# A change to a kernel

A Trainium2 kernel in Tile for eight cores. Each change is traced through the code before it is run; then its result is given, and at the end why.

## The inputs

From the reference program:

~~~python
D_MODEL = 1024
BATCH = 1
SEQ = 256
DEPTH = 2
HEAD_DIM = 64
ROT_DIM = HEAD_DIM // 4
ROPE_THETA = 500000.0
QBLK = 128
DILATED_GROUPS = ((128, 1), (512, 4), (2048, 16))
A_HEADS_PER_GROUP = 2
A_HEADS = A_HEADS_PER_GROUP * len(DILATED_GROUPS)
B_HEADS = 4
IDX_HEADS = 4
IDX_DIM = 64
DSA_TOPK = 256
C_HEADS = 4
D_HEADS = 4
N_BRANCH = 4
D_FF = 2816
LN_EPS = 1e-5
DEEPNORM_ALPHA = (2 * DEPTH) ** 0.25
DEEPNORM_BETA = (8 * DEPTH) ** -0.25
A_QKV_W = 3 * A_HEADS * HEAD_DIM
B_QKV_W = 3 * B_HEADS * HEAD_DIM
IDX_Q_W = IDX_HEADS * IDX_DIM
IDX_K_W = IDX_DIM
IDX_W_W = IDX_HEADS
C_QKV_W = 3 * C_HEADS * HEAD_DIM
D_QKV_W = 3 * D_HEADS * HEAD_DIM
FG_W = D_HEADS
GATE_W = N_BRANCH * D_MODEL
OFF_B = A_QKV_W
OFF_IQ = OFF_B + B_QKV_W
OFF_IK = OFF_IQ + IDX_Q_W
OFF_IW = OFF_IK + IDX_K_W
OFF_C = OFF_IW + IDX_W_W
OFF_D = OFF_C + C_QKV_W
OFF_FG = OFF_D + D_QKV_W
OFF_GATE = OFF_FG + FG_W
N_IN = OFF_GATE + GATE_W
F32 = jnp.float32
~~~

The reference program's inputs, by name, type and shape, before any split over the cores:

~~~text
x: bfloat16 [1, 256, 1024]
c: bfloat16 [1, 1024]
ada_w: bfloat16 [2, 1024, 9216]
ada_b: bfloat16 [2, 9216]
ln_g: bfloat16 [2, 3, 1024]
ln_b: bfloat16 [2, 3, 1024]
ffn_w_in: bfloat16 [2, 2, 1024, 5632]
ffn_w_out: bfloat16 [2, 2, 2816, 1024]
mix_w_in: bfloat16 [2, 1024, 7880]
mix_b_gate: bfloat16 [2, 4096]
mix_b_forget: bfloat16 [2, 4]
mix_w_branch: bfloat16 [2, 896, 1024]
mix_w_out: bfloat16 [2, 1024, 1024]
~~~

## The kernel

This version passes the check below. Parts that the changes do not touch are left out, as marked.

~~~python
import numpy as np
import ml_dtypes
from concourse import bass, mybir
BF = mybir.dt.bfloat16
F32 = mybir.dt.float32
ALU = mybir.AluOpType
ACT = mybir.ActivationFunctionType
AX = mybir.AxisListType
GROUPS = [list(range(8))]
ALPHA = 4.0 ** 0.25
EPS = 1e-5
NEG = -1e30
# ... lines 13 to 17 left out
def _consts():
    bf = ml_dtypes.bfloat16
    p = np.arange(128)
    ident = np.eye(128, dtype=np.float32)
    mask_a = np.zeros((8, 64, 3, 256), np.float32)
    mask_q = np.zeros((8, 128, 256), np.float32)
    mask_c = np.zeros((8, 128, 2, 128), np.float32)
    k = np.arange(256)
    for r in range(8):
# ... lines 27 to 29 left out
        for g, dil in enumerate((1, 4, 16)):
# ... lines 31 to 33 left out
        mask_q[r] = np.where(k[None, :] <= tq[:, None], 0.0, NEG)
# ... lines 35 to 46 left out
    for r in range(8):
        for t in range(2):
            for sl in range(7):
                blk = (4 * r if r < 7 else 26) + sl
                rot = blk < 12 or 18 <= blk < 26
                rope[r, :, t, :, sl] = table(t) if sl < 4 and rot else plain
            ropei[r, :, :, 4 + t] = table(t)
        for sl in range(4):
            ropei[r, :, :, sl] = table(r % 2)
# ... lines 56 to 61 left out
    return dict(ident=ident.astype(bf), identf=ident, mask_a=mask_a.astype(bf), mask_q=mask_q.astype(bf),
                mask_c=mask_c.astype(bf), rope=rope, ropei=ropei, ntri=ntri.astype(bf), u=u)
def kernel(tc, ins, outs):
    nc = tc.nc
    V, S, G, T = nc.vector, nc.scalar, nc.gpsimd, nc.tensor
    out = outs[0]
    pid = nc.partition_id()
    half = pid % 2
    hd = pid // 2
    sub = hd % 2
    jj = pid // 4
    C = {n: nc.inline_tensor(a, name=f"cst_{n}") for n, a in _consts().items()}
    with tc.sbuf_pool(name="const", bufs=1) as cp, tc.sbuf_pool(name="wts", bufs=1) as wp, \
            tc.sbuf_pool(name="act", bufs=1) as ap, tc.sbuf_pool(name="work", bufs=2) as wk, \
            tc.psum_pool(name="ps", bufs=1) as pp:
        def psum(shape, dt=F32):
            return pp.tile(shape, dt, tag="bank", name="bank", bufs=6)
        c8 = cp.tile([8, 128], BF, name="c8")
        nc.sync.dma_start(out=c8[:], in_=ins["c"][0, :].rearrange("(a b) -> a b", a=8))
        ident = cp.tile([128, 128], BF, name="ident")
        nc.scalar.dma_start(out=ident[:], in_=C["ident"][:, :])
        xt = cp.tile([128, 2, 1024], BF, name="xt", tag="xl")
        nc.scalar.dma_start(out=xt[:], in_=ins["x"][0].rearrange("(t p) f -> p t f", p=128))
        ada_parts = [(0, 0, 384), (0, 3072, 768), (1, 0, 384), (1, 3072, 768)]
        ada_t = []
        for i, (l, off, n) in enumerate(ada_parts):
            t = wp.tile([128, 8, n], BF, name=f"ada{i}", tag=f"ada{i % 2}")
            ada_t.append(t)
        gate_on = [None]
        def ld(out, in_):
            d = nc.sync.dma_start(out=out, in_=in_)
            if gate_on[0] is not None:
                tc.add_manual_dep(d.ins, gate_on[0].ins.name,
                                  mybir.DependencyInfo(mybir.DependencyClass.Sync, mybir.DependencyReason.DATA),
                                  reason="keep the DMA rings clear for exchanges")
        def load_ada(i):
            l, off, n = ada_parts[i]
            ld(
# ... lines 100 to 117 stand in the diff
                Wt["in", l, f] = wp.tile([128, 8, 2, FH], BF, name=f"win{l}{f}", tag="win", bufs=2)
            t = Wt["in", l, f]
            for u in us:
                ld(
                    out=t[:, :, u, :],
                    in_=ins["ffn_w_in"][l, f, :, bass.ds(pid * FH + u * 2816, FH)].rearrange("(k p) n -> p k n", p=128))
        def load_ffn_out(l, f):
            t = wp.tile([128, 3, 1024], BF, name=f"wout{l}{f}", tag="wout", bufs=2)
            ld(
                out=t[:, 0:2, :],
                in_=ins["ffn_w_out"][l, f, bass.ds(pid * FH, 256), :].rearrange("(k p) n -> p k n", p=128))
            ld(out=t[0:96, 2, :], in_=ins["ffn_w_out"][l, f, bass.ds(pid * FH + 256, 96), :])
            Wt["out", l, f] = t
        def load_wq(l):
            t = wp.tile([128, 8, QC], BF, name=f"wq{l}", tag="wq", bufs=1)
# ... lines 133 to 138 stand in the diff
        def load_wg(l):
            t = wp.tile([128, 8, 4, 128], BF, name=f"wg{l}", tag="wg", bufs=1)
            for i in range(4):
                ld(
                    out=t[:, :, i, :],
                    in_=ins["mix_w_in"][l, :, bass.ds(pid * 128 + (OFF_GATE + i * 1024), 128)].rearrange("(k p) n -> p k n", p=128))
            Wt["g", l] = t
        def load_wb(l):
            t = wp.tile([64, 14, 128], BF, name=f"wb{l}", tag="wb", bufs=1)
            ld(out=t[:], in_=ins["mix_w_branch"][l, :, bass.ds(pid * 128, 128)].rearrange("(h p) n -> p h n", p=64))
            Wt["b", l] = t
        def load_wo(l):
# ... lines 151 to 156 stand in the diff
        mask_c = cp.tile([128, 2, 128], BF, name="mask_c")
        rope = cp.tile([128, 2, 2, 7, 16], F32, name="rope")
        ropei = cp.tile([128, 2, 6, 16], F32, name="ropei")
        ntri = cp.tile([128, 2, 128], BF, name="ntri")
        um = cp.tile([128, 2, 256], F32, name="um")
        bfr = cp.tile([128, 8], BF, name="bfr")
# ... lines 163 to 171 stand in the diff
            ld(out=um[:], in_=C["u"][:, :, :])
        lastg = []
        def load_c3():
# ... lines 175 to 180 stand in the diff
        csb = cp.tile([8, 128], BF, name="csb")
        V.tensor_tensor(out=csb[:], in0=c8[:], in1=ce[:], op=ALU.mult)
        pc = psum([128, 8], BF)
        T.transpose(out=pc[:], in_=csb[:], identity=ident[0:8, 0:8])
        condT = cp.tile([128, 8], BF, name="condT")
# ... lines 186 to 230 stand in the diff
            for j in range(nt):
# ... lines 232 to 350 stand in the diff
                for k in range(8):
# ... lines 352 to 379 stand in the diff
                r1 = ap.tile([128, 7, 16], F32, name="r1", bufs=2)
                r2 = ap.tile([128, 7, 2, 8], F32, name="r2", bufs=2)
                V.tensor_tensor(out=r1[:, 0:nb], in0=sv[:, :, 0:16], in1=tab[:, 0], op=ALU.mult)
                rot = sv[:, :, 0:16].rearrange("p b (h i) -> p b h i", h=2)[:, :, ::-1, :]
                V.tensor_tensor(out=r2[:, 0:nb], in0=rot, in1=tab[:, 1].rearrange("p b (h i) -> p b h i", h=2), op=ALU.mult)
                V.tensor_tensor(out=dst[:, :, 0:16], in0=r1[:, 0:nb], in1=r2[:, 0:nb].rearrange("p b h i -> p b (h i)"), op=ALU.add)
            pI = psum([128, 512])
            uh = bass.ds(half * 128, 128)
            for k in range(8):
                T.matmul(pI[:, 0:256], u[:, k, uh], wi[:, k, 0:256], start=k == 0, stop=k == 7)
            for k in range(8):
                T.matmul(pI[:, 384:388], u[:, k, uh], wi[:, k, 320:324], start=k == 0, stop=k == 7)
            for t in range(2):
                for k in range(8):
                    T.matmul(pI[:, 256 + 64 * t:320 + 64 * t], u[:, k, t * 128:t * 128 + 128], wi[:, k, 256:320], start=k == 0, stop=k == 7)
            gI = ap.tile([128, 6, 64], BF, name="gI")
            rotate(gI[:], pI[:, 0:384], ropei[:], 6)
            wq4 = ap.tile([128, 4], F32, name="wq4")
            V.tensor_copy(out=wq4[:], in_=pI[:, 384:388])
            pj = ap.tile([128, 2, QC], BF, name="pj")
            pa = ap.tile([128, 2, 8, QC], BF, name="pa")
            def project(t):
                pq = psum([128, 512])
# ... lines 403 to 407 left out
            pT = psum([128, 4, 128], BF)
            for i in range(2):
                T.transpose(out=pT[:, i, :], in_=gI[:, 2 * i:2 * i + 2, :].rearrange("p h d -> p (h d)"), identity=ident[:])
            for i in range(2):
                for lo in (0, 64):
                    T.transpose(out=pT[lo:lo + 64, 2 + i, :], in_=gI[:, 4 + i, :], identity=ident[:])
# ... lines 414 to 416 left out
            for t in range(2):
                allgather(pa[:, t], pj[:, t], "R p c -> S p R c")
            P = pa[:].rearrange("p t r c -> p t (r c)")
            pi = []
            for lo in (0, 64):
                ps = psum([128, 2, 256])
                for i in range(2):
                    T.matmul(ps[:, i, :], qkI[lo:lo + 64, i, :], qkI[lo:lo + 64, 2:4, :].rearrange("p t k -> p (t k)"), start=True, stop=True)
                pi.append(ps)
            r4 = ap.tile([128, 2, 2, 256], F32, name="r4")
            for i in range(2):
                S.activation(out=r4[:, i], in_=pi[i][:], func=ACT.Relu)
            sc = ap.tile([128, 256], F32, name="sc")
            prev = mask_q
            for h in (0, 2, 1, 3):
                V.scalar_tensor_tensor(out=sc[:], in0=r4[:, h % 2, h // 2, :], scalar=wq4[:, h:h + 1], in1=prev[:], op0=ALU.mult, op1=ALU.add)
                prev = sc
            m8 = ap.tile([128, 8], F32, name="m8", bufs=2)
            def top8():
                m8 = ap.tile([128, 8], F32, name="m8", bufs=2)
                V.max(out=m8[:], in_=sc[:])
                V.match_replace(out=sc[:], in_to_replace=m8[:], in_values=sc[:], imm_value=-3e38)
            eg = ap.tile([128, 4, 256], F32, name="eg")
            for i in range(4):
                pg = psum([128, 256])
                for k in range(8):
                    T.matmul(pg[:], wg[:, k, i, :], u[:, k, :], start=k == 0, stop=k == 7)
                S.activation(out=eg[:, i, :], in_=pg[:], func=ACT.Tanh, scale=0.5, bias=bgo[:, l * 4 + i:l * 4 + i + 1])
            S.preload_act_table_set("natural_log_exp_and_others")
# ... lines 446 to 453 left out
            g3, g1 = (pid // 6) * 260, ((pid + 4) // 6) * 260
# ... lines 455 to 461 left out
            def blk(t, off):
                return Pf[:, bass.ds(off + t * TS, 64)]
            fcol = ap.tile([128, 2], F32, name="fcol")
            gate_on[0] = V.tensor_scalar(out=fcol[:], in0=P[:, :, 7 * QC + 448:7 * QC + 452][:, :, bass.ds(hd, 1)].rearrange("p t c -> p (t c)"),
                                         scalar1=bfr[:, l * 4:l * 4 + 4][:, bass.ds(hd, 1)], scalar2=None, op0=ALU.add)
            loads()
            wb, wo = Wt["b", l], Wt["o", l]
            pQ = psum([64, 6, 128], BF)
            for i, off in enumerate((qB, qC, qD, *qA)):
                T.transpose(out=pQ[:, i, :], in_=Pf[:, bass.ds(off + half * TS, 64)], identity=ident[:])
            qT = ap.tile([64, 6, 128], BF, name="qT")
            S.activation(out=qT[:], in_=pQ[:], func=ACT.Copy, scale=0.125)
            kT = ap.tile([64, 6, 256], BF, name="kT")
            for b, offs in enumerate(((kB, kC, kD), kA)):
# ... lines 476 to 483 left out
            ys = wk.tile([64, 320], BF, name="ys", bufs=1)
            yb = wk.tile([64, 128], BF, name="yb", bufs=1)
            def stick_scores(stop):
                ps = psum([128, 2, 128])
# ... lines 488 to 490 left out
                return ps
            pC = stick_scores(True)
            qs = bass.ds(sub * 64, 64)
            pA = pp.tile([128, 4, 256], F32, tag="bankA", name="bankA")
            for g in range(3):
                T.matmul(pA[0:64, g, :], qT[:, 3 + g, qs], kT[:, 3 + g, :], start=True, stop=False)
                T.matmul(pA[0:64, g, :], ident[0:64, 0:64], mask_a[:, g, :], start=False, stop=True)
            pC2 = stick_scores(False)
            pB = psum([128, 256])
            T.matmul(pB[:], qT[:, 0, :], kT[:, 0, :], start=True, stop=False)
            T.matmul(pB[:], ident[:], mask_q[:], start=False, stop=False)
            pD = psum([128, 256])
            T.matmul(pD[:], qT[:, 2, :], kT[:, 2, :], start=True, stop=False)
            T.matmul(pD[:], ident[:], mask_q[:], start=False, stop=False)
            ca = ap.tile([128, 2, 128], F32, name="ca")
            fa = ap.tile([128, 2], F32, name="fa")
            S.activation(out=fa[:], in_=fcol[:], func=ACT.Abs)
            S.activation(out=ca[:], in_=pC[:], func=ACT.Abs)
            S.activation(out=fa[:], in_=fa[:], func=ACT.Exp, scale=-1.0)
            S.activation(out=ca[:], in_=ca[:], func=ACT.Exp, scale=-1.0)
            S.activation(out=fa[:], in_=fa[:], func=ACT.Ln, bias=1.0)
            S.activation(out=ca[:], in_=ca[:], func=ACT.Ln, bias=1.0)
            V.tensor_scalar(out=fcol[:], in0=fcol[:], scalar1=-1.0, scalar2=0.0, op0=ALU.mult, op1=ALU.max)
            top8()
            fb = ap.tile([128, 2, 128], F32, name="fb")
            nax = wk.tile([64, 1], F32, name="nax")
            V.tensor_reduce(out=nax[:], in_=pA[0:64, 0:3, :].rearrange("p g k -> p (g k)"), axis=AX.X, op=ALU.max, negate=True)
            for t in range(2):
                V.tensor_scalar(out=fb[:, t, :], in0=onesf[:], scalar1=fa[:, t:t + 1], scalar2=fcol[:, t:t + 1], op0=ALU.mult, op1=ALU.add)
            T.matmul(pD[:], fb[:, 0, :], um[:, 0, :], start=False, stop=False)
            T.matmul(pD[:, 128:256], fb[:, 1, :], um[:, 1, 128:256], start=False, stop=True)
            eA = wk.tile([64, 768], BF, name="eA", bufs=1)
            sA = wk.tile([64, 1], F32, name="sA")
            S.activation(out=eA[:], in_=pA[0:64, 0:3, :].rearrange("p g k -> p (g k)"), func=ACT.Exp, bias=nax[:], accum_out=sA[:])
            spm = ap.tile([128, 2, 128], BF, name="spm")
            V.scalar_tensor_tensor(out=spm[:], in0=pC[:], scalar=0.0, in1=ca[:], op0=ALU.max, op1=ALU.add)
# ... lines 527 to 529 left out
            S.activation(out=aC[:], in_=pC2[:], func=ACT.Exp)
            pO = psum([128, 128])
            for t in range(2):
                T.matmul(pO[0:64, :], blk(t, vC), aC[:, t, :], start=t == 0, stop=t == 1)
            S.activation(out=ys[:, 128:256], in_=pO[0:64, :], func=ACT.Copy)
            top8()
            ndx = wk.tile([128, 1], F32, name="ndx")
            V.tensor_reduce(out=ndx[:], in_=pD[:], axis=AX.X, op=ALU.max, negate=True)
            eD = wk.tile([128, 256], BF, name="eD", bufs=1)
            sD = wk.tile([128, 1], F32, name="sD")
            S.activation(out=eD[:], in_=pD[:], func=ACT.Exp, bias=ndx[:], accum_out=sD[:])
            V.reciprocal(out=sA[:], in_=sA[:])
            top8()
            V.tensor_scalar(out=eA[:], in0=eA[:], scalar1=sA[:], scalar2=None, op0=ALU.mult)
            pPT = psum([128, 6, 64], BF)
            for i in range(6):
                T.transpose(out=pPT[:, i, :], in_=eA[:, i * 128:i * 128 + 128], identity=ident[0:64, 0:64])
            aA = ap.tile([128, 6, 64], BF, name="aA")
            S.activation(out=aA[:], in_=pPT[:], func=ACT.Copy)
            V.reciprocal(out=sD[:], in_=sD[:])
            V.tensor_scalar(out=eD[:], in0=eD[:], scalar1=sD[:], scalar2=None, op0=ALU.mult)
            pO2 = psum([128, 128])
            for i in range(6):
                T.matmul(pO2[0:64, 0:64], blk(i % 2, vA[i // 2]), aA[:, i, :], start=i == 0, stop=i == 5)
            S.activation(out=ys[:, 256:320], in_=pO2[0:64, 0:64], func=ACT.Copy)
            pPT = psum([128, 2, 128], BF)
            for t in range(2):
                T.transpose(out=pPT[:, t, :], in_=eD[:, t * 128:t * 128 + 128], identity=ident[:])
            aD = ap.tile([128, 2, 128], BF, name="aD")
            S.activation(out=aD[:], in_=pPT[:], func=ACT.Copy)
            pO = psum([128, 128])
# ... lines 561 to 564 left out
            V.tensor_scalar(out=pen[:], in0=sc[:], scalar1=-2e38, scalar2=NEG, op0=ALU.is_ge, op1=ALU.mult)
            V.tensor_copy(out=ys[:, 0:128], in_=pO[0:64, :])
            yg = wk.tile([64, 8, 320], BF, name="yg", bufs=1)
            allgather(yg[:], ys[:], "R p f -> S p R f")
            T.matmul(pB[:], ident[:], pen[:], start=False, stop=True)
            nbx = wk.tile([128, 1], F32, name="nbx")
            V.tensor_reduce(out=nbx[:], in_=pB[:], axis=AX.X, op=ALU.max, negate=True)
            eB = wk.tile([128, 256], BF, name="eB", bufs=1)
            sB = wk.tile([128, 1], F32, name="sB")
            S.activation(out=eB[:], in_=pB[:], func=ACT.Exp, bias=nbx[:], accum_out=sB[:])
            S.preload_act_table_set("exp_and_others")
            V.reciprocal(out=sB[:], in_=sB[:])
            V.tensor_scalar(out=eB[:], in0=eB[:], scalar1=sB[:], scalar2=None, op0=ALU.mult)
            pPT = psum([128, 2, 128], BF)
            for t in range(2):
                T.transpose(out=pPT[:, t, :], in_=eB[:, t * 128:t * 128 + 128], identity=ident[:])
            aB = ap.tile([128, 2, 128], BF, name="aB")
            V.tensor_copy(out=aB[:], in_=pPT[:])
            pO = psum([128, 128])
            for t in range(2):
                T.matmul(pO[0:64, :], blk(t, vB), aB[:, t, :], start=t == 0, stop=t == 1)
# ... lines 586 to 641 stand in the diff
~~~

## The check

Each version is built for the chip and then run in the instruction-level simulator with its race detector on. The run must end, and the outputs must be finite and agree with the reference within bounds. A version can fail by a data race, a semaphore race, a deadlock, NaN or inf, wrong values, a read of memory that it has not written, or a refusal by the build. The simulator fills memory that was never written with NaN and refuses most reads of bytes that still belong to an earlier tile. Tile gives a tile its slot at its first write; tiles of one tag take their slots in the order in which the code first writes them, while other ready work may be reordered; a deadlock over slots is found when the kernel is built.

## Change 1, to the kernel above

~~~diff
--- before.py
+++ after.py
@@ -100,18 +100,6 @@
                 out=ada_t[i][:],
                 in_=ins["ada_w"][l, :, bass.ds(pid * n + off, n)].rearrange("(k p) n -> p k n", p=128))
         load_ada(0)
-        adab = cp.tile([72, 2, 128], BF, name="adab")
-        nc.scalar.dma_start(out=adab[:], in_=ins["ada_b"].rearrange("l (a b) -> a l b", b=128))
-        lnv = cp.tile([96, 128], BF, name="lnv")
-        nc.scalar.dma_start(out=lnv[0:48, :], in_=ins["ln_g"].rearrange("l s (a b) -> (l s a) b", b=128))
-        nc.scalar.dma_start(out=lnv[48:96, :], in_=ins["ln_b"].rearrange("l s (a b) -> (l s a) b", b=128))
-        bgv = cp.tile([64, 128], BF, name="bgv")
-        nc.scalar.dma_start(out=bgv[:], in_=ins["mix_b_gate"].rearrange("l (a b) -> (l a) b", b=128))
-        xown = cp.tile([128, 2, 128], BF, name="xown")
-        nc.scalar.dma_start(out=xown[:], in_=ins["x"][0].rearrange("(t p) f -> p t f", p=128)[:, :, bass.ds(pid * 128, 128)])
-        lnro = cp.tile([1, 2, 6, 128], BF, name="lnro")
-        for i, nm in enumerate(("ln_g", "ln_b")):
-            nc.scalar.dma_start(out=lnro[:, i, :, :], in_=ins[nm][:, :, bass.ds(pid * 128, 128)].rearrange("l s f -> (l s) f").unsqueeze(0))
         Wt = {}
         def load_ffn_in(l, f, us=(0, 1)):
             if us[0] == 0:
@@ -133,6 +121,7 @@
             for c0, cn, off in ((0, 256, ((pid * 13 + 6) // 7) * 128), (256, 196, pid * 192 + OFF_C)):
                 ld(out=t[:, :, c0:c0 + cn], in_=ins["mix_w_in"][l, :, bass.ds(off, cn)].rearrange("(k p) n -> p k n", p=128))
             Wt["q", l] = t
+        def load_wi(l):
             t = wp.tile([128, 8, 324], BF, name=f"wi{l}", tag="wi", bufs=1)
             ld(out=t[:], in_=ins["mix_w_in"][l, :, OFF_IQ:OFF_IQ + 324].rearrange("(k p) n -> p k n", p=128))
             Wt["i", l] = t
@@ -151,6 +140,18 @@
             t = wp.tile([128, 8, 128], BF, name=f"wo{l}", tag="wo", bufs=1)
             ld(out=t[:], in_=ins["mix_w_out"][l, :, bass.ds(pid * 128, 128)].rearrange("(k p) n -> p k n", p=128))
             Wt["o", l] = t
+        adab = cp.tile([72, 2, 128], BF, name="adab")
+        ld(out=adab[:], in_=ins["ada_b"].rearrange("l (a b) -> a l b", b=128))
+        lnv = cp.tile([96, 128], BF, name="lnv")
+        ld(out=lnv[0:48, :], in_=ins["ln_g"].rearrange("l s (a b) -> (l s a) b", b=128))
+        ld(out=lnv[48:96, :], in_=ins["ln_b"].rearrange("l s (a b) -> (l s a) b", b=128))
+        bgv = cp.tile([64, 128], BF, name="bgv")
+        ld(out=bgv[:], in_=ins["mix_b_gate"].rearrange("l (a b) -> (l a) b", b=128))
+        xown = cp.tile([128, 2, 128], BF, name="xown")
+        ld(out=xown[:], in_=ins["x"][0].rearrange("(t p) f -> p t f", p=128)[:, :, bass.ds(pid * 128, 128)])
+        lnro = cp.tile([1, 2, 6, 128], BF, name="lnro")
+        for i, nm in enumerate(("ln_g", "ln_b")):
+            ld(out=lnro[:, i, :, :], in_=ins[nm][:, :, bass.ds(pid * 128, 128)].rearrange("l s f -> (l s) f").unsqueeze(0))
         load_ffn_in(0, 0, (0,))
         mask_a = cp.tile([64, 3, 256], BF, name="mask_a")
         mask_q = cp.tile([128, 256], BF, name="mask_q")
@@ -163,9 +164,9 @@
         def load_c1():
             ld(out=rope[:], in_=C["rope"][bass.ds(pid, 1), :, :, :, :, :].rearrange("r p t c b d -> (r p) t c b d"))
             ld(out=ropei[:], in_=C["ropei"][bass.ds(pid, 1), :, :, :, :].rearrange("r p c b d -> (r p) c b d"))
-            ld(out=mask_q[:], in_=C["mask_q"][bass.ds(pid, 1), :, :].rearrange("r p k -> (r p) k"))
             ld(out=bfr[:], in_=ins["mix_b_forget"].rearrange("l h -> (l h)").unsqueeze(0).broadcast_to([128, 8]))
         def load_c2():
+            ld(out=mask_q[:], in_=C["mask_q"][bass.ds(pid, 1), :, :].rearrange("r p k -> (r p) k"))
             ld(out=mask_a[:], in_=C["mask_a"][bass.ds(pid, 1), :, :, :].rearrange("r p g k -> (r p) g k"))
             ld(out=mask_c[:], in_=C["mask_c"][bass.ds(pid, 1), :, :, :].rearrange("r p t k -> (r p) t k"))
             ld(out=ntri[:], in_=C["ntri"][:, :, :])
@@ -175,6 +176,14 @@
             lastg.append(cp.tile([128, 2, 1024], BF, name="lastg", tag="xl"))
             for i, nm in enumerate(("ln_g", "ln_b")):
                 ld(out=lastg[0][:, i, :], in_=ins[nm][1, 2:3, :].broadcast_to([128, 1024]))
+        man = tc.manual_schedule(engines={mybir.EngineType.PE, mybir.EngineType.Activation, mybir.EngineType.DVE})
+        man.__enter__()
+        onesb = cp.tile([1, 128], BF, name="onesb")
+        V.memset(onesb[:], 1.0)
+        onesf = cp.tile([128, 128], F32, name="onesf")
+        V.memset(onesf[:], 1.0)
+        wrm = cp.tile([128, 512], BF, name="wrm")
+        V.memset(wrm[:], 0.0)
         ce = cp.tile([8, 128], F32, name="ce")
         S.activation(out=ce[:], in_=c8[:], func=ACT.Tanh, scale=0.5)
         V.tensor_scalar(out=ce[:], in0=ce[:], scalar1=0.5, scalar2=0.5, op0=ALU.mult, op1=ALU.add)
@@ -186,45 +195,30 @@
         V.tensor_copy(out=condT[:], in_=pc[:])
         identf = cp.tile([128, 128], F32, name="identf")
         V.tensor_copy(out=identf[:], in_=ident[:])
-        onesb = cp.tile([1, 128], BF, name="onesb")
-        V.memset(onesb[:], 1.0)
-        onesf = cp.tile([128, 128], F32, name="onesf")
-        V.memset(onesf[:], 1.0)
-        mhalf = cp.tile([128, 2], F32, name="mhalf")
-        V.memset(mhalf[:], -0.5)
-        xT = cp.tile([128, 8, 256], BF, name="xT")
-        for b in range(2):
-            px = psum([128, 4, 256], BF)
-            for c in range(4):
-                for t in range(2):
-                    T.transpose(out=px[:, c, t * 128:t * 128 + 128], in_=xt[:, t, (4 * b + c) * 128:(4 * b + c + 1) * 128], identity=ident[:])
-            V.tensor_copy(out=xT[:, 4 * b:4 * b + 4, :], in_=px[:])
+        mod = cp.tile([128, 2, 72], F32, name="mod")
         adabT = cp.tile([128, 2, 72], F32, name="adabT")
         lnT = cp.tile([128, 96], F32, name="lnT")
         bgT = cp.tile([128, 8, 8], F32, name="bgT")
-        pv = psum([128, 2, 72], BF)
-        for l in range(2):
-            T.transpose(out=pv[:, l, :], in_=adab[:, l, :], identity=ident[0:72, 0:72])
-        V.tensor_copy(out=adabT[:], in_=pv[:])
-        pv = psum([128, 160], BF)
-        T.transpose(out=pv[:, 0:96], in_=lnv[:], identity=ident[0:96, 0:96])
-        T.transpose(out=pv[:, 96:160], in_=bgv[:], identity=ident[0:64, 0:64])
-        V.tensor_copy(out=lnT[:], in_=pv[:, 0:96])
-        V.tensor_copy(out=bgT[:], in_=pv[:, 96:160].rearrange("p (a b) -> p a b", b=8))
         bgo = cp.tile([128, 8], F32, name="bgo")
-        V.tensor_scalar(out=bgo[:], in0=bgT[:, :, bass.ds(pid, 1)].rearrange("p a b -> p (a b)"), scalar1=0.5, scalar2=None, op0=ALU.mult)
-        mod = cp.tile([128, 2, 72], F32, name="mod")
-        def allgather(dst, src, pattern):
+        Av = cp.tile([128, 6, 8], F32, name="Av")
+        Bv = cp.tile([128, 6, 8], F32, name="Bv")
+        Grow = cp.tile([128, 6, 128], F32, name="Grow")
+        LNa = cp.tile([128, 2, 6, 128], F32, name="LNa")
+        def gather(dst, src, **pattern):
             with tc.collective(replica_groups=GROUPS, shared_outs=[dst], sems=1) as cc:
                 (r,) = cc.sems
-                cc.remote_dma_broadcast_einops(dst, src, remote_sem=r, repeat=pattern)
+                cc.remote_dma_broadcast_einops(dst, src, remote_sem=r, **pattern)
                 cc.wait_inc(r, 16, acquire=[dst])
+        def allgather(dst, src, pattern):
+            gather(dst, src, repeat=pattern)
         def alltoall(dst, src, pattern):
-            with tc.collective(replica_groups=GROUPS, shared_outs=[dst], sems=1) as cc:
-                (r,) = cc.sems
-                cc.remote_dma_broadcast_einops(dst, src, remote_sem=r, rearrange=pattern)
-                cc.wait_inc(r, 16, acquire=[dst])
-        def compute_mod(i):
+            gather(dst, src, rearrange=pattern)
+        def warm(n):
+            pw = pp.tile([128, 4, 256], F32, tag="bankA", name="bankA")
+            for _ in range(n):
+                T.matmul(pw[:, 0:2, :], ident[:], wrm[:], start=True, stop=True)
+        mos = {}
+        def mod_send(i):
             l, off, n = ada_parts[i]
             nt = n // 128
             pm = psum([128, nt])
@@ -232,119 +226,145 @@
                 for k in range(8):
                     T.matmul(pm[:, j:j + 1], ada_t[i][:, k, j * 128:j * 128 + 128], condT[:, k:k + 1], start=k == 0, stop=k == 7)
             mo = cp.tile([128, nt], F32, name=f"mo{i}")
-            V.tensor_copy(out=mo[:], in_=pm[:])
-            mr = cp.tile([128, 8, nt], F32, name=f"mr{i}")
-            allgather(mr[:], mo[:], "R p f -> S p R f")
-            a = off // 128
-            return V.tensor_tensor(out=mod[:, l, a:a + 8 * nt], in0=mr[:].rearrange("p r n -> p (r n)"), in1=adabT[:, l, a:a + 8 * nt], op=ALU.add)
-        Av = cp.tile([128, 6, 8], F32, name="Av")
-        Bv = cp.tile([128, 6, 8], F32, name="Bv")
-        Grow = cp.tile([128, 6, 128], F32, name="Grow")
-        LNa = cp.tile([128, 2, 6, 128], F32, name="LNa")
-        def prep_sub(l, s):
+            ins_ = V.tensor_copy(out=mo[:], in_=pm[:])
+            mos[i] = cp.tile([128, 8, nt], F32, name=f"mr{i}")
+            allgather(mos[i][:], mo[:], "R p f -> S p R f")
+            return ins_
+        def mod_recv(i):
+            l, off, n = ada_parts[i]
+            nt, a = n // 128, off // 128
+            V.tensor_tensor(out=mod[:, l, a:a + 8 * nt], in0=mos[i][:].rearrange("p r n -> p (r n)"), in1=adabT[:, l, a:a + 8 * nt], op=ALU.add)
+        def prep_affine(l, s, E):
             i = l * 3 + s
             sh = mod[:, l, (3 * s) * 8:(3 * s) * 8 + 8]
             sc = mod[:, l, (3 * s + 1) * 8:(3 * s + 1) * 8 + 8]
-            V.tensor_scalar(out=Av[:, i, :], in0=sc, scalar1=1.0, scalar2=None, op0=ALU.add)
+            E.tensor_scalar(out=Av[:, i, :], in0=sc, scalar1=1.0, scalar2=None, op0=ALU.add)
             if i == 0:
-                V.tensor_copy(out=Bv[:, i, :], in_=sh)
+                E.tensor_copy(out=Bv[:, i, :], in_=sh)
             else:
                 g = lnT[:, (i - 1) * 8:i * 8]
                 b = lnT[:, 48 + (i - 1) * 8:48 + i * 8]
-                V.tensor_tensor(out=Bv[:, i, :], in0=Av[:, i, :], in1=b, op=ALU.mult)
-                V.tensor_tensor(out=Bv[:, i, :], in0=Bv[:, i, :], in1=sh, op=ALU.add)
-                V.tensor_tensor(out=Av[:, i, :], in0=Av[:, i, :], in1=g, op=ALU.mult)
+                E.tensor_tensor(out=Bv[:, i, :], in0=Av[:, i, :], in1=b, op=ALU.mult)
+                E.tensor_tensor(out=Bv[:, i, :], in0=Bv[:, i, :], in1=sh, op=ALU.add)
+                E.tensor_tensor(out=Av[:, i, :], in0=Av[:, i, :], in1=g, op=ALU.mult)
+        def prep_gate(l, s):
+            i = l * 3 + s
+            m = 0.5 if s == 1 else 0.25
             gc = wk.tile([128, 1], F32, name="gc")
-            V.tensor_copy(out=gc[:], in_=mod[:, l, (3 * s + 2) * 8:(3 * s + 2) * 8 + 8][:, bass.ds(pid, 1)])
+            G.tensor_scalar(out=gc[:], in0=mod[:, l, (3 * s + 2) * 8:(3 * s + 2) * 8 + 8][:, bass.ds(pid, 1)], scalar1=1.0, scalar2=m, op0=ALU.add, op1=ALU.mult)
             dg = wk.tile([128, 128], F32, name="dg")
-            V.tensor_scalar(out=dg[:], in0=identf[:], scalar1=gc[:], scalar2=None, op0=ALU.mult)
+            G.tensor_scalar(out=dg[:], in0=identf[:], scalar1=gc[:], scalar2=None, op0=ALU.mult)
             pg = psum([128, 128])
             T.matmul(pg[:], onesf[:], dg[:], start=True, stop=True)
-            m = 0.5 if s == 1 else 0.25
-            V.tensor_scalar(out=Grow[:, i, :], in0=pg[:], scalar1=1.0, scalar2=m, op0=ALU.add, op1=ALU.mult)
-        gmod = compute_mod(0)
-        prep_sub(0, 0)
-        gate_on[0] = gmod
+            S.activation(out=Grow[:, i, :], in_=pg[:], func=ACT.Copy)
+        gate_on[0] = mod_send(0)
         load_ffn_in(0, 0, (1,))
         load_ffn_out(0, 0)
         load_ada(1)
         load_wq(0)
-        lnv2 = lnro[:].rearrange("p i s f -> p (i s f)")
-        LNf = LNa[:].rearrange("p i s f -> p (i s f)")
-        for i in range(3):
-            pl = psum([128, 512])
-            T.matmul(pl[:], onesb[:], lnv2[:, i * 512:i * 512 + 512], start=True, stop=True)
-            S.activation(out=LNf[:, i * 512:i * 512 + 512], in_=pl[:], func=ACT.Copy, scale=ALPHA)
+        px = []
+        for b in range(2):
+            p_ = psum([128, 4, 256], BF)
+            for c in range(4):
+                for t in range(2):
+                    T.transpose(out=p_[:, c, t * 128:t * 128 + 128], in_=xt[:, t, (4 * b + c) * 128:(4 * b + c + 1) * 128], identity=ident[:])
+            px.append(p_)
+        pv = psum([128, 2, 72], BF)
+        for l in range(2):
+            T.transpose(out=pv[:, l, :], in_=adab[:, l, :], identity=ident[0:72, 0:72])
+        V.tensor_copy(out=adabT[:], in_=pv[:])
+        mod_recv(0)
+        prep_affine(0, 0, V)
+        def affine(u, c, src, i):
+            if c in (1, 4, 7):
+                S.activation(out=u[:, c, :], in_=src, func=ACT.Identity, scale=Av[:, i, c:c + 1], bias=Bv[:, i, c:c + 1])
+            else:
+                V.tensor_scalar(out=u[:, c, :], in0=src, scalar1=Av[:, i, c:c + 1], scalar2=Bv[:, i, c:c + 1], op0=ALU.mult, op1=ALU.add)
         def first_u():
             u = wk.tile([128, 8, 256], BF, name="u", bufs=1)
             for c in range(8):
-                V.tensor_scalar(out=u[:, c, :], in0=xT[:, c, :], scalar1=Av[:, 0, c:c + 1], scalar2=Bv[:, 0, c:c + 1], op0=ALU.mult, op1=ALU.add)
+                affine(u, c, px[c // 4][:, c % 4, :], 0)
             xa = wk.tile([128, 2, 128], F32, name="xa", bufs=1)
-            V.tensor_scalar(out=xa[:], in0=xown[:], scalar1=ALPHA, scalar2=None, op0=ALU.mult)
+            G.tensor_scalar(out=xa[:], in0=xown[:], scalar1=ALPHA, scalar2=None, op0=ALU.mult)
             return u, xa
-        def finish_y(i, ps, xa):
-            payf = wk.tile([128, 132], F32, name="pay", bufs=1)
-            pay = payf[:].bitcast(BF)
-            st = payf[:, 128:132]
-            t1 = wk.tile([128, 2, 128], F32, name="t1", bufs=1)
-            sq = wk.tile([128, 2, 128], F32, name="sq", bufs=1)
-            for t in range(2):
-                V.tensor_tensor(out=t1[:, t, :], in0=ps[:, t, :], in1=Grow[:, i, :], op=ALU.mult)
-                V.scalar_tensor_tensor(out=pay[:, t * 128:t * 128 + 128], in0=t1[:, t, :], scalar=1.0, in1=xa[:, t, :], op0=ALU.mult, op1=ALU.add, accum_out=st[:, t:t + 1])
-                S.activation(out=sq[:, t, :], in_=pay[:, t * 128:t * 128 + 128], func=ACT.Square, accum_out=st[:, 2 + t:3 + t])
-            yr = wk.tile([128, 8, 132], F32, name="yr", bufs=1)
+        def prep_vectors():
+            pv = psum([128, 160], BF)
+            T.transpose(out=pv[:, 0:96], in_=lnv[:], identity=ident[0:96, 0:96])
+            T.transpose(out=pv[:, 96:160], in_=bgv[:], identity=ident[0:64, 0:64])
+            V.tensor_copy(out=lnT[:], in_=pv[:, 0:96])
+            V.tensor_copy(out=bgT[:], in_=pv[:, 96:160].rearrange("p (a b) -> p a b", b=8))
+            V.tensor_scalar(out=bgo[:], in0=bgT[:, :, bass.ds(pid, 1)].rearrange("p a b -> p (a b)"), scalar1=0.5, scalar2=None, op0=ALU.mult)
+            lnv2 = lnro[:].rearrange("p i s f -> p (i s f)")
+            LNf = LNa[:].rearrange("p i s f -> p (i s f)")
+            for i in range(3):
+                pl = psum([128, 512])
+                T.matmul(pl[:], onesb[:], lnv2[:, i * 512:i * 512 + 512], start=True, stop=True)
+                S.activation(out=LNf[:, i * 512:i * 512 + 512], in_=pl[:], func=ACT.Copy, scale=ALPHA)
+        def finish_y(i, t, ps, xa):
+            payf = wk.tile([128, 66], F32, name=f"pay{t}", bufs=1)
+            pay = payf[:].bitcast(BF)[:, 0:128]
+            t1 = wk.tile([128, 128], F32, name="t1")
+            sq = wk.tile([128, 128], F32, name="sq")
+            V.tensor_tensor(out=t1[:], in0=ps[:], in1=Grow[:, i, :], op=ALU.mult)
+            V.scalar_tensor_tensor(out=pay, in0=t1[:], scalar=1.0, in1=xa[:, t, :], op0=ALU.mult, op1=ALU.add, accum_out=payf[:, 64:65])
+            S.activation(out=sq[:], in_=pay, func=ACT.Square, scale=1.0 / 32, accum_out=payf[:, 65:66])
+            yr = wk.tile([128, 8, 66], F32, name=f"yr{t}", bufs=1)
             allgather(yr[:], payf[:], "R p f -> S p R f")
             return yr, pay
-        gst = [None]
-        def stats(yr):
-            m4 = wk.tile([128, 4], F32, name="m4")
-            gst[0] = V.tensor_reduce(out=m4[:], in_=yr[:, :, 128:132].rearrange("p r s -> p s r"), axis=AX.X, op=ALU.add)
-            V.tensor_scalar(out=m4[:], in0=m4[:], scalar1=1.0 / 1024, scalar2=None, op0=ALU.mult)
-            var = wk.tile([128, 2], F32, name="var")
-            V.tensor_tensor(out=var[:], in0=m4[:, 0:2], in1=m4[:, 0:2], op=ALU.mult)
-            V.tensor_tensor(out=var[:], in0=m4[:, 2:4], in1=var[:], op=ALU.subtract)
-            rs = wk.tile([128, 2], F32, name="rs")
-            V.tensor_scalar(out=var[:], in0=var[:], scalar1=EPS, scalar2=None, op0=ALU.add)
-            G.tensor_tensor(out=rs[:], in0=var[:], in1=mhalf[:], op=ALU.pow)
-            nm = wk.tile([128, 2], F32, name="nm")
-            V.scalar_tensor_tensor(out=nm[:], in0=m4[:, 0:2], scalar=-1.0, in1=rs[:], op0=ALU.mult, op1=ALU.mult)
-            return rs, nm
-        def layer_norm(i, yr, pay, loads=None):
-            rs, nm = stats(yr)
+        def moments(yr):
+            m2 = wk.tile([128, 2], F32, name="m2")
+            red = V.tensor_reduce(out=m2[:], in_=yr[:, :, 64:66].rearrange("p r s -> p s r"), axis=AX.X, op=ALU.add)
+            var = wk.tile([128, 1], F32, name="var")
+            V.scalar_tensor_tensor(out=var[:], in0=m2[:, 0:1], scalar=-1.0 / (1024 * 1024), in1=m2[:, 0:1], op0=ALU.mult, op1=ALU.mult)
+            V.tensor_tensor(out=var[:], in0=m2[:, 1:2], in1=var[:], op=ALU.add)
+            rs = wk.tile([128, 1], F32, name="rs", bufs=4)
+            G.tensor_scalar(out=rs[:], in0=var[:], scalar1=EPS, scalar2=-0.5, op0=ALU.add, op1=ALU.pow)
+            return red, m2, rs
+        def neg_mean(m2, rs):
+            nm = wk.tile([128, 1], F32, name="nm", bufs=4)
+            V.scalar_tensor_tensor(out=nm[:], in0=m2[:, 0:1], scalar=-1.0 / 1024, in1=rs[:], op0=ALU.mult, op1=ALU.mult)
+            return nm
+        def normalize(z, yr, rs, nm):
+            yv = yr[:].bitcast(BF)[:, :, 0:128]
+            V.tensor_scalar(out=z[:, 0:5], in0=yv[:, 0:5], scalar1=rs[:], scalar2=nm[:], op0=ALU.mult, op1=ALU.add)
+            S.activation(out=z[:, 5:8], in_=yv[:, 5:8], func=ACT.Identity, scale=rs[:], bias=nm[:])
+        def layer_norm(i, ys, loads=None):
+            st = [moments(ys[t][0]) for t in range(2)]
             if loads:
-                gate_on[0] = gst[0]
+                gate_on[0] = st[1][0]
                 loads()
             z = wk.tile([128, 2, 8, 128], BF, name="z", bufs=1)
-            for t in range(2):
-                V.tensor_scalar(out=z[:, t], in0=yr[:].bitcast(BF)[:, :, t * 128:t * 128 + 128], scalar1=rs[:, t:t + 1], scalar2=nm[:, t:t + 1], op0=ALU.mult, op1=ALU.add)
+            xa = wk.tile([128, 2, 128], F32, name="xa", bufs=1)
+            nms = []
+            for t in range(2):
+                nms.append(neg_mean(*st[t][1:]))
+                normalize(z[:, t], ys[t][0], st[t][2], nms[t])
+            pz = [psum([128, 4, 256], BF) for _ in range(2)]
+            for t in range(2):
+                for c in range(8):
+                    T.transpose(out=pz[c // 4][:, c % 4, t * 128:t * 128 + 128], in_=z[:, t, c, :], identity=ident[:])
             u = wk.tile([128, 8, 256], BF, name="u", bufs=1)
-            for b in range(4):
-                pz = psum([128, 2, 256], BF)
-                for c in range(2):
-                    for t in range(2):
-                        T.transpose(out=pz[:, c, t * 128:t * 128 + 128], in_=z[:, t, 2 * b + c, :], identity=ident[:])
-                c = 2 * b
-                V.tensor_scalar(out=u[:, c, :], in0=pz[:, 0, :], scalar1=Av[:, i, c:c + 1], scalar2=Bv[:, i, c:c + 1], op0=ALU.mult, op1=ALU.add)
-                S.activation(out=u[:, c + 1, :], in_=pz[:, 1, :], func=ACT.Identity, scale=Av[:, i, c + 1:c + 2], bias=Bv[:, i, c + 1:c + 2])
-            xa = wk.tile([128, 2, 128], F32, name="xa", bufs=1)
-            for t in range(2):
-                V.tensor_scalar(out=xa[:, t, :], in0=pay[:, t * 128:t * 128 + 128], scalar1=rs[:, t:t + 1], scalar2=nm[:, t:t + 1], op0=ALU.mult, op1=ALU.add)
+            for c in range(8):
+                affine(u, c, pz[c // 4][:, c % 4, :], i)
+            for t in range(2):
+                G.tensor_scalar(out=xa[:, t, :], in0=ys[t][1], scalar1=st[t][2][:], scalar2=nms[t][:], op0=ALU.mult, op1=ALU.add)
                 G.tensor_tensor(out=xa[:, t, :], in0=xa[:, t, :], in1=LNa[:, 0, i - 1, :], op=ALU.mult)
                 G.tensor_tensor(out=xa[:, t, :], in0=xa[:, t, :], in1=LNa[:, 1, i - 1, :], op=ALU.add)
             return u, xa
-        def ffn(l, s, u, xa, loads=None):
+        def ffn(l, s, u, xa, mid=None, loads=None, post=None):
             f = 0 if s == 0 else 1
             win, wout = Wt["in", l, f], Wt["out", l, f]
             hT = wk.tile([128, 3, 256], BF, name="hT", bufs=1)
             chunks = ((0, 128), (128, 128), (256, 96))
+            pg = [psum([128, 256]) for _ in range(3)]
+            for k in range(8):
+                for i, (r0, rn) in enumerate(chunks):
+                    T.matmul(pg[i][0:rn], win[:, k, 0, r0:r0 + rn], u[:, k, :], start=k == 0, stop=k == 7)
             es = []
             for i, (r0, rn) in enumerate(chunks):
-                pg = psum([128, 256])
-                for k in range(8):
-                    T.matmul(pg[0:rn], win[:, k, 0, r0:r0 + rn], u[:, k, :], start=k == 0, stop=k == 7)
                 e = wk.tile([128, 256], F32, name="e", bufs=3)
-                S.activation(out=e[0:rn], in_=pg[0:rn], func=ACT.Tanh, scale=0.5)
-                V.scalar_tensor_tensor(out=e[0:rn], in0=e[0:rn], scalar=1.0, in1=pg[0:rn], op0=ALU.add, op1=ALU.mult)
+                S.activation(out=e[0:rn], in_=pg[i][0:rn], func=ACT.Tanh, scale=0.5)
+                V.scalar_tensor_tensor(out=e[0:rn], in0=e[0:rn], scalar=1.0, in1=pg[i][0:rn], op0=ALU.add, op1=ALU.mult)
                 es.append(e)
             for i, (r0, rn) in enumerate(chunks):
                 pu = psum([128, 256])
@@ -352,28 +372,34 @@
                     T.matmul(pu[0:rn], win[:, k, 1, r0:r0 + rn], u[:, k, :], start=k == 0, stop=k == 7)
                 V.tensor_tensor(out=hT[0:rn, i, :], in0=es[i][0:rn], in1=pu[0:rn], op=ALU.mult)
             part = wk.tile([128, 2, 1024], BF, name="part", bufs=1)
-            for t in range(2):
-                for n in range(2):
-                    po = psum([128, 512])
-                    for k, rn in enumerate((128, 128, 96)):
-                        T.matmul(po[:], hT[0:rn, k, t * 128:t * 128 + 128], wout[0:rn, k, n * 512:n * 512 + 512], start=k == 0, stop=k == 2)
-                    if n == 0:
-                        V.tensor_copy(out=part[:, t, n * 512:n * 512 + 512], in_=po[:])
-                    else:
-                        S.activation(out=part[:, t, n * 512:n * 512 + 512], in_=po[:], func=ACT.Copy)
-            rec = wk.tile([128, 8, 2, 128], BF, name="rec", bufs=1)
-            alltoall(rec[:], part[:], "R p t (S f) -> S p R t f")
-            ps = psum([128, 2, 128])
-            for r in range(8):
-                mm = T.matmul(ps[:].rearrange("p t f -> p (t f)"), ident[:], rec[:, r].rearrange("p t f -> p (t f)"), start=r == 0, stop=r == 7)
-                if r == 0 and loads:
+            rec = wk.tile([128, 2, 8, 128], BF, name="rec", bufs=1)
+            for t in range(2):
+                po = [psum([128, 512]) for _ in range(2)]
+                for k, rn in enumerate((128, 128, 96)):
+                    for n in range(2):
+                        T.matmul(po[n][:], hT[0:rn, k, t * 128:t * 128 + 128], wout[0:rn, k, n * 512:n * 512 + 512], start=k == 0, stop=k == 2)
+                V.tensor_copy(out=part[:, t, 0:512], in_=po[0][:])
+                S.activation(out=part[:, t, 512:1024], in_=po[1][:], func=ACT.Copy)
+                alltoall(rec[:, t], part[:, t], "R p (S f) -> S p R f")
+            if mid:
+                mid()
+            else:
+                warm(4)
+            ys = []
+            for t in range(2):
+                pt = psum([128, 128])
+                for r in range(8):
+                    mm = T.matmul(pt[:], ident[:], rec[:, t, r], start=r == 0, stop=r == 7)
+                if t == 1 and loads:
                     gate_on[0] = mm
                     loads()
-            return finish_y(l * 3 + s, ps, xa)
-        def mixer(l, u, xa, loads, mods=None):
+                ys.append(finish_y(l * 3 + s, t, pt, xa))
+            if post:
+                post()
+            warm(4)
+            return ys
+        def mixer(l, u, xa, loads):
             wq, wg, wi = Wt["q", l], Wt["g", l], Wt["i", l]
-            man = tc.manual_schedule(engines={mybir.EngineType.PE, mybir.EngineType.Activation, mybir.EngineType.DVE})
-            man.__enter__()
             def rotate(dst, src, tab, nb):
                 sv = src.rearrange("p (b d) -> p b d", d=64)
                 S.activation(out=dst[:, :, 16:64], in_=sv[:, :, 16:64], func=ACT.Copy)
@@ -586,56 +612,68 @@
             V.tensor_copy(out=yb[:], in_=pO[0:64, :])
             yg2 = wk.tile([64, 8, 128], BF, name="yg2", bufs=1)
             allgather(yg2[:], yb[:], "R p f -> S p R f")
-            man.__exit__(None, None, None)
-            if mods:
-                mods()
-            pbr = [psum([128, 256]) for _ in range(4)]
             mg = ap.tile([128, 4, 256], F32, name="mg")
-            def gated(i):
-                V.scalar_tensor_tensor(out=mg[:, i, :], in0=eg[:, i, :], scalar=1.0, in1=pbr[i][:], op0=ALU.add, op1=ALU.mult)
             ya = yg[:, :, 256:320].rearrange("p (j s h) q -> p j h s q", j=2, s=2, h=2)
+            pbr = psum([128, 256])
             for j in range(2):
-                T.matmul(pbr[0][:].rearrange("p (h s q) -> p h s q", h=2, s=2), wb[:, j, :], ya[:, j], start=j == 0, stop=j == 1)
-            gated(0)
-            for bi, w0, src, c0 in ((2, 6, yg, 128), (3, 10, yg, 0), (1, 2, yg2, 0)):
+                T.matmul(pbr[:].rearrange("p (h s q) -> p h s q", h=2, s=2), wb[:, j, :], ya[:, j], start=j == 0, stop=j == 1)
+            V.scalar_tensor_tensor(out=mg[:, 0, :], in0=eg[:, 0, :], scalar=1.0, in1=pbr[:], op0=ALU.add, op1=ALU.mult)
+            for bi, w0, c0 in ((2, 6, 128), (3, 10, 0)):
+                pbr = psum([128, 256])
                 for h in range(4):
-                    T.matmul(pbr[bi][:].rearrange("p (s q) -> p s q", s=2), wb[:, w0 + h, :], src[:, 2 * h:2 * h + 2, c0:c0 + 128], start=h == 0, stop=h == 3)
-                gated(bi)
-                if bi != 1:
-                    V.tensor_tensor(out=mg[:, 0, :], in0=mg[:, 0, :], in1=mg[:, bi, :], op=ALU.add)
-            mb = wk.tile([128, 256], BF, name="mb", bufs=1)
-            V.tensor_tensor(out=mb[:], in0=mg[:, 0, :], in1=mg[:, 1, :], op=ALU.add)
-            mr = wk.tile([128, 8, 256], BF, name="mr", bufs=1)
-            allgather(mr[:], mb[:], "R p f -> S p R f")
-            ps = psum([128, 2, 128])
-            for t in range(2):
+                    T.matmul(pbr[:].rearrange("p (s q) -> p s q", s=2), wb[:, w0 + h, :], yg[:, 2 * h:2 * h + 2, c0:c0 + 128], start=h == 0, stop=h == 3)
+                V.scalar_tensor_tensor(out=mg[:, bi, :], in0=eg[:, bi, :], scalar=1.0, in1=pbr[:], op0=ALU.add, op1=ALU.mult)
+                V.tensor_tensor(out=mg[:, 0, :], in0=mg[:, 0, :], in1=mg[:, bi, :], op=ALU.add)
+            mb = wk.tile([128, 2, 128], BF, name="mb", bufs=1)
+            mr = wk.tile([128, 2, 8, 128], BF, name="mr", bufs=1)
+            pbs = []
+            for t in range(2):
+                pbr = psum([128, 128])
+                for h in range(4):
+                    T.matmul(pbr[:], wb[:, 2 + h, :], yg2[:, 2 * h + t, :], start=h == 0, stop=h == 3)
+                pbs.append(pbr)
+            for t in range(2):
+                sl = slice(t * 128, t * 128 + 128)
+                V.scalar_tensor_tensor(out=mg[:, 1, sl], in0=eg[:, 1, sl], scalar=1.0, in1=pbs[t][:], op0=ALU.add, op1=ALU.mult)
+            for t in range(2):
+                sl = slice(t * 128, t * 128 + 128)
+                V.tensor_tensor(out=mb[:, t, :], in0=mg[:, 0, sl], in1=mg[:, 1, sl], op=ALU.add)
+                allgather(mr[:, t], mb[:, t], "R p f -> S p R f")
+            warm(4)
+            ys = []
+            for t in range(2):
+                pt = psum([128, 128])
                 for k in range(8):
-                    T.matmul(ps[:, t, :], mr[:, k, t * 128:t * 128 + 128], wo[:, k, :], start=k == 0, stop=k == 7)
-            return finish_y(l * 3 + 1, ps, xa)
+                    T.matmul(pt[:], mr[:, t, k, :], wo[:, k, :], start=k == 0, stop=k == 7)
+                ys.append(finish_y(l * 3 + 1, t, pt, xa))
+            warm(4)
+            return ys
         def seq(*fs):
             return lambda: [f(*a) for f, *a in fs]
         u, xa = first_u()
-        yr, pay = ffn(0, 0, u, xa, load_c1)
-        compute_mod(1)
-        prep_sub(0, 1)
-        prep_sub(0, 2)
-        u, xa = layer_norm(1, yr, pay, seq((load_wg, 0)))
-        yr, pay = mixer(0, u, xa, seq((load_c2,), (load_wb, 0), (load_ada, 2), (load_wo, 0), (load_ada, 3), (load_ffn_in, 0, 1), (load_ffn_out, 0, 1)),
-                        seq((compute_mod, 2), (compute_mod, 3), (prep_sub, 1, 0), (prep_sub, 1, 1), (prep_sub, 1, 2)))
-        u, xa = layer_norm(2, yr, pay, seq((load_ffn_in, 1, 0), (load_ffn_out, 1, 0), (load_wq, 1)))
-        yr, pay = ffn(0, 2, u, xa)
-        u, xa = layer_norm(3, yr, pay, seq((load_wg, 1)))
-        yr, pay = ffn(1, 0, u, xa)
-        u, xa = layer_norm(4, yr, pay)
-        yr, pay = mixer(1, u, xa, seq((load_wb, 1), (load_wo, 1), (load_ffn_in, 1, 1), (load_ffn_out, 1, 1), (load_c3,)))
-        u, xa = layer_norm(5, yr, pay)
-        yr, pay = ffn(1, 2, u, xa)
-        rs, nm = stats(yr)
+        ys = ffn(0, 0, u, xa, seq((prep_vectors,), (mod_send, 1), (prep_gate, 0, 0)), seq((load_wi, 0), (load_c1,)),
+                 seq((mod_recv, 1), (prep_affine, 0, 1, G), (prep_gate, 0, 1), (prep_affine, 0, 2, G), (prep_gate, 0, 2)))
+        u, xa = layer_norm(1, ys, seq((load_c2,), (load_wg, 0)))
+        ys = mixer(0, u, xa, seq((load_wb, 0), (load_wo, 0), (load_ffn_in, 0, 1), (load_ffn_out, 0, 1), (load_ffn_in, 1, 0)))
+        u, xa = layer_norm(2, ys, seq((load_ada, 2), (load_ada, 3)))
+        ys = ffn(0, 2, u, xa, seq((mod_send, 2), (mod_send, 3)), seq((load_ffn_out, 1, 0),),
+                 seq((mod_recv, 2), (mod_recv, 3), (prep_affine, 1, 0, G), (prep_gate, 1, 0)))
+        u, xa = layer_norm(3, ys, seq((load_wq, 1), (load_wi, 1)))
+        ys = ffn(1, 0, u, xa, seq((prep_affine, 1, 1, G), (prep_gate, 1, 1), (prep_affine, 1, 2, G), (prep_gate, 1, 2)))
+        u, xa = layer_norm(4, ys, seq((load_wg, 1)))
+        ys = mixer(1, u, xa, seq((load_wb, 1), (load_wo, 1), (load_ffn_in, 1, 1), (load_ffn_out, 1, 1), (load_c3,)))
+        u, xa = layer_norm(5, ys)
+        ys = ffn(1, 2, u, xa)
+        st = [moments(ys[t][0]) for t in range(2)]
         o = wk.tile([128, 2, 8, 128], BF, name="o", tag="z", bufs=1)
         ob = wk.tile([128, 2, 1024], BF, name="ob", tag="part", bufs=1)
+        nms = [neg_mean(*st[t][1:]) for t in range(2)]
+        lg = lastg[0]
         for t in range(2):
-            V.tensor_scalar(out=o[:, t], in0=yr[:].bitcast(BF)[:, :, t * 128:t * 128 + 128], scalar1=rs[:, t:t + 1], scalar2=nm[:, t:t + 1], op0=ALU.mult, op1=ALU.add)
+            normalize(o[:, t], ys[t][0], st[t][2], nms[t])
             of = o[:, t].rearrange("p r f -> p (r f)")
-            V.tensor_tensor(out=of, in0=of, in1=lastg[0][:, 0, :], op=ALU.mult)
-            V.tensor_tensor(out=ob[:, t, :], in0=of, in1=lastg[0][:, 1, :], op=ALU.add)
-            nc.sync.dma_start(out=out[0, t * 128:t * 128 + 128, :], in_=ob[:, t, :])
+            for E, cs in ((V, slice(0, 768)), (G, slice(768, 1024))):
+                E.tensor_tensor(out=of[:, cs], in0=of[:, cs], in1=lg[:, 0, cs], op=ALU.mult)
+                E.tensor_tensor(out=ob[:, t, cs], in0=of[:, cs], in1=lg[:, 1, cs], op=ALU.add)
+            (nc.sync if t == 0 else nc.scalar).dma_start(out=out[0, t * 128:t * 128 + 128, :], in_=ob[:, t, :])
+        man.__exit__(None, None, None)
~~~

### Trace

1. Hunks in order.
- h1: removes the `adab`, `lnv`, `bgv`, `xown`, `lnro` loads from the scalar queue.
- h2: splits `load_wi` out of `load_wq`.
- h3: issues the removed loads through `ld` before `load_ffn_in(0, 0, (0,))`.
- h4: moves `mask_q` from `load_c1` to `load_c2`.
- h5: opens `manual_schedule` for PE, Activation and DVE; adds `wrm` and moves the memsets.
- h6: removes `xT` and `mhalf`; splits `compute_mod` into `mod_send`/`mod_recv`; adds `warm` on tag `bankA`; gate preparation goes to G.
- h7: per-token-half `pay{t}`, `yr{t}`, `rec[:, t]`; new `moments`, `normalize`, `affine`.
- h8: FFN matmuls interleave over several PSUM tiles.
- h9: the mixer tail splits `mr` by t.
- h10: new call sequence; the final normalisation is shared by V, S and G.

2. Names. `lnv`, `bgv` and `lnro` are loaded under the same names before `prep_vectors`, and `adab` before its transposes. `onesb`, `onesf` and `wrm` are memset before use. `mhalf` is gone, and its only printed reader, the old `stats`, is gone too. `lnT` is written in `prep_vectors`, the first entry of `mid` in `ffn(0, 0)`, while `prep_affine(0, 1, G)` runs in `post`. `prep_affine(0, 0, V)` takes the `i == 0` branch and reads no `lnT`. Some mixer lines are left out; the printed ones name nothing that was removed.

3. Do weights arrive before their reads? `Wt["i", 0]` is set in the `loads` of `ffn(0, 0)`, `Wt["g", 0]` and `mask_q` in layer_norm(1), both before `mixer(0)` looks them up. `Wt["i", 1]` and `Wt["q", 1]` are set in layer_norm(3), `Wt["g", 1]` in layer_norm(4). `Wt["out", 1, 0]` is set by the loads inside `ffn(0, 2)`, whose own lookup is `Wt["out", 0, 1]`. Every lookup has an entry.

4. Could the weight slots form a cycle? Tag `win` has 2 slots: (0,0), (0,1), then (1,0) in mixer 0, which needs (0,0) freed; `ffn(0, 0)` is over by then. (1,1) in mixer 1 needs (0,1), finished in `ffn(0, 2)`. Tag `wout`: (1,0) needs (0,0), free; (1,1) needs (0,1), free. Tag `ada0`: part 2 follows `mod_send(0)`; `ada1`: part 3 follows `mod_send(1)`. `lastg` takes `xl` after the `px` transposes. Each release precedes its gated load in program order, and no gate instruction needs its own loads.

5. PSUM slots: tag `bank` has six, `bankA` is 4*256*4 = 4096 bytes, two banks, so eight in all. With PE, ACT and DVE in program order, are more than six ever held? At the start: `pc`, `pm`, `px[0]`, `px[1]`, `pv`; `px` is held until `first_u`, so five. The FFN's three `pg` take the sixth slot and those of `pc` and `pm`, already copied out. The next three `pu` need at most the slots of `px` and `pv`, whose readers precede them. For `po`, the three `pg` are long consumed. In `mid`, one `pv`, three `pl`, one `pm` and one `pg` are consumed in turn. The mixer tail holds at most two `pbs` plus a passing tile. In every case the instruction that releases a slot stands earlier in the program, so no cycle forms.

6. `warm`: `pw[:, 0:2, :]` is 2*256 fp32 = 2048 bytes, one bank, against 512 columns of `wrm`. The output is shaped 2x256 and the moving operand 512; the counts agree at 512, the limit of one matmul. The Trainium skill gives a column limit and no rule on dimension grouping, so a build shape check is a small residual risk. Reuse of `bankA` after the mixer: the reads of `pA` by V and S, `nax` and `eA`, precede the next `warm`, and the slot release orders them. The contents of `pw` are never read.

7. Bank conflicts: `affine` sends c = 1, 4, 7 to S and the rest to V, so S and V both read `px[0]` and `px[1]`. The Trainium skill's PSUM page says two engines on one bank and quadrant collide even when both read. Both accesses are to one tile, and Tile serialises same-bank pairs of two engines within a tensor. The interleaved groups `pg[i]` and `po[n]` are separate tiles, so separate banks, and one `start=True` cannot clear another's bits.

8. Payload: `payf` is 66 fp32 = 264 bytes: bf16 0:128 fills fp32 0:64, sums sit at 64 and 65. All 66 words are written before the send. `yr[:].bitcast(BF)[:, :, 0:128]` strides 132 bf16, so rank blocks line up. `Square` with scale 1/32 sums y*y/1024; `var` is -(s/1024)^2 plus that. `rs` is (var + EPS)^-0.5 and `nm` is -mean*rs. The statistics match the removed code.

9. Collectives: alltoall per half, "R p (S f) -> S p R f", takes `part[:, t]` of 1024 columns to `rec[:, t]` of 8x128; the matmuls read `rec[:, t, r]`. Two collectives go into parts of one tile, each with its own `sems=1` and `acquire=[dst]`. Could t = 1's arrivals meet t = 0's wait? Each `gather` opens its own collective and semaphore, and `dst` slices are disjoint. Peers' reuse of `rec` is covered by `shared_outs=[dst]`, declared for each slice.

10. Is a PE wait on G circular? `prep_gate` matmuls need `dg` from G, which needs `mod`. For (0,0) that is columns 16 to 23, received by `mod_recv(0)` earlier. For (0,1) and (0,2), part 1 was sent in `mid` and received first in `post`. Nothing earlier on G depends on those PE results: the `finish_y` gathers stand before `post` and need only `Grow[0]`, made in `mid`. (1,1) and (1,2) read part 3, received in `ffn(0, 2)`. All three producers run ahead of their consumer.

11. Gate values: `gc` = (g + 1)*m on G, the diagonal spread by `onesf`; the old code applied the same formula after the matmul. G touches only SBUF, `mod`, `identf`, `xown`, `payf` and `Av` among its operands, so no PSUM operand reaches it. `pow` moved from tensor_tensor to tensor_scalar on G; the skill is silent on that form.

12. Mixer tail: `yg2[:, 2 * h + t, :]` is the s = t half of the removed `2h:2h+2` slice, and `eg[:, 1, sl]` uses the same 128 columns. `mr[:, t, k, :]` is [128, 128] against `wo[:, k, :]`. The sums are unchanged.

13. Small buffers: `m2` has two slots and both halves live together, exactly two; `rs` and `nm` have four. `xa` is rewritten on G only after the old one's reads in `finish_y`. `o` takes `z` after its transposes; `ob` takes `part` after the sends; V covers 0:768 and G 768:1024, disjoint. Large growth is offset by the lost 4 KiB of `xT`.

14. Weighing: no fault was found. The riskiest new access is `affine`'s two-engine read of one bank, closed by Tile's per-tensor bank tracking and by `px[c // 4][:, c % 4, :]` staying inside one tile. Next come `warm`'s operand shape and global program order, where every slot release was found earlier in the program. The forecast is a pass.

Verdict before the run: it passes the check (chance of passing: 79 in 100).

### Result

The version was refused by the build.

~~~text
AssertionError: tensor_scalar on nc.gpsimd: op0=add and op1=pow must each be one of bypass, add, subtract, mult, max, min, is_equal, is_gt, is_ge, is_le, is_lt, the Pool engine's TENSOR_SCALAR op set (neuron-cc: NCC_IXCG966 "Instruction engine check failed (Pool)"; a bit-vector op pair is a Vector-engine-only form there, NCC_IBIR766). not_equal and the bit-vector ops run on nc.vector.tensor_scalar; divide, pow, mod and abs_max on neither engine's tensor_scalar
~~~

## Trying a fix

The message rejects a `tensor_scalar` on `nc.gpsimd` because `op1=pow` lies outside the listed Pool set; `op0=add` is in that set. The line is in `moments`: `G.tensor_scalar(out=rs[:], in0=var[:], scalar1=EPS, scalar2=-0.5, op0=ALU.add, op1=ALU.pow)`. The change fused the removed EPS addition and `G.tensor_tensor(..., in1=mhalf[:], op=ALU.pow)` into it. The message also excludes `pow` from the Vector engine's `tensor_scalar`, so changing engine is no cure. A repair can supply the power as the two-tensor form that the passing kernel used, with an exponent tile of -0.5. The addition can stay on G. The other printed `G.tensor_scalar` calls use only `add` and `mult`; `prep_affine` on G passes `add`. Both calls of `moments`, in `layer_norm` and at the end, are mended by the one body.

~~~diff
--- before.py
+++ after.py
@@ -185,4 +185,6 @@
         wrm = cp.tile([128, 512], BF, name="wrm")
         V.memset(wrm[:], 0.0)
+        mhalf = cp.tile([128, 1], F32, name="mhalf")
+        V.memset(mhalf[:], -0.5)
         ce = cp.tile([8, 128], F32, name="ce")
         S.activation(out=ce[:], in_=c8[:], func=ACT.Tanh, scale=0.5)
@@ -319,5 +321,6 @@
             V.tensor_tensor(out=var[:], in0=m2[:, 1:2], in1=var[:], op=ALU.add)
             rs = wk.tile([128, 1], F32, name="rs", bufs=4)
-            G.tensor_scalar(out=rs[:], in0=var[:], scalar1=EPS, scalar2=-0.5, op0=ALU.add, op1=ALU.pow)
+            G.tensor_scalar(out=var[:], in0=var[:], scalar1=EPS, scalar2=None, op0=ALU.add)
+            G.tensor_tensor(out=rs[:], in0=var[:], in1=mhalf[:], op=ALU.pow)
             return red, m2, rs
         def neg_mean(m2, rs):
~~~

The remaining `tensor_scalar` on G has only `add`, and `pow` returns to the `tensor_tensor` form that the kernel already built with. `mhalf` is [128, 1] like `var` and `rs`, costs 4 bytes per partition before padding, and is written long before `moments`. The in-place `var` is ordered by Tile. The main risk is a second fault hidden by this early refusal, in the whole-kernel manual order, the per-half collectives or the shape of `warm`. Chance of passing: 70 in 100.

The patched version passed the check.

The pass confirms that the `tensor_tensor` form with a -0.5 tile builds and gives values within bounds; the patched version was not run on a chip. The patch cures the fault for the check. It gives up only the fusion in `moments`: G now runs two instructions there and `mhalf` comes back. No other printed line needed mending. Keeping `EPS` on V was another choice.

## Why change 1 failed

The rule that decides the case comes from the build's message: each engine's `tensor_scalar` has its own set of operations, and the check looks at both operations of the pair, so one illegal member refuses the instruction. Before the change these lines were safe because V's `tensor_scalar` did only the addition and the power ran on G as `tensor_tensor`, a form outside that set.

On a chip. The build refuses this version, so no program exists and nothing reaches a chip.

The trace in hindsight. Step 11 went wrong. It noted "`pow` moved from tensor_tensor to tensor_scalar on G" and went on, and step 14 did not carry the point into the verdict, ranking `affine` and `warm`'s operand shape as the risks instead. Operand memory was checked for G, but the operation pair was assumed legal.

The printed diff held a hint: the removed code made `mhalf` as a whole tensor of -0.5 and spent a `tensor_scalar` on V for the epsilon alone, where one instruction with two immediates would have been shorter. That detour suggested, without proving it, that `pow` was usable only as a two-tensor form on Pool. Step 2 treated `mhalf` as merely unread, and step 8 checked only the arithmetic of `rs`.

Step 1 miscounts: it numbers ten hunks where the diff has nine, since the mixer tail and the new call sequence stand in one hunk. It also puts the gate preparation on G in h6 and `rec[:, t]` in h7, where the diff has them in its seventh and eighth hunks. The lines of `warm` and `affine`, which step 14 ranked as risks, stand unchanged in the patched version, which passed.

To carry over. When a change moves an operation such as `pow` into another instruction form on the Pool engine, check that form's own operation list for that engine, because being accepted in `tensor_tensor` does not make it legal in `tensor_scalar`.
